# A change to a kernel

A Trainium2 kernel in raw Bass. Each change is traced through the code before it is run; then its result is given, and at the end why.

## The inputs

From the reference program:

~~~python
D_MODEL = 2048
BATCH = 1
SEQ = 512
DEPTH = 1
D_INNER = D_MODEL
GLA_WIDTH = D_INNER // 2
GLA_HEADS = 4
GLA_HEAD_V = GLA_WIDTH // GLA_HEADS
GLA_HEAD_K = GLA_HEAD_V // 2
GLA_KEY_WIDTH = GLA_HEADS * GLA_HEAD_K
GLA_LOWRANK = 16
GLA_TAU = 16.0
HGRN_WIDTH = D_INNER - GLA_WIDTH
HGRN_EXPAND = 128
HGRN_HEADS = HGRN_WIDTH // HGRN_EXPAND
HGRN_HEAD_V = HGRN_WIDTH // HGRN_HEADS
CHUNK = 64
EPS = 1e-6
SPLIT_SIZES = (GLA_KEY_WIDTH, GLA_KEY_WIDTH, GLA_WIDTH, GLA_WIDTH, GLA_LOWRANK,
               HGRN_WIDTH, HGRN_WIDTH, HGRN_WIDTH, HGRN_WIDTH)
D_PROJ = sum(SPLIT_SIZES)
kernel_name = "hymba_gla_hgrn2_parallel_layer"
_drawn_inputs = setup_inputs
def setup_inputs(seed: int = 0) -> dict:
    key = jax.random.key(seed)
    ks = jax.random.split(key, 12)
    f32 = jnp.float32
    x = jax.random.normal(ks[0], (BATCH, SEQ, D_MODEL), f32)
    norm_w = 1.0 + 0.02 * jax.random.normal(ks[1], (DEPTH, D_MODEL), f32)
    w_in = jax.random.normal(ks[2], (DEPTH, D_MODEL, D_PROJ), f32) * D_MODEL ** -0.5
    gla_w_up = jax.random.normal(ks[3], (DEPTH, GLA_LOWRANK, GLA_KEY_WIDTH), f32) * GLA_LOWRANK ** -0.5
    gla_b_up = 0.1 * jax.random.normal(ks[4], (DEPTH, GLA_KEY_WIDTH), f32)
    gla_norm_w = 1.0 + 0.02 * jax.random.normal(ks[5], (DEPTH, GLA_WIDTH), f32)
    hgrn_lb_logits = 0.5 * jax.random.normal(ks[6], (DEPTH + 1, HGRN_WIDTH), f32)
    hgrn_norm_w = 1.0 + 0.02 * jax.random.normal(ks[7], (DEPTH, HGRN_WIDTH), f32)
    w_out = jax.random.normal(ks[8], (DEPTH, D_INNER, D_MODEL), f32) * D_INNER ** -0.5
    final_norm_w = 1.0 + 0.02 * jax.random.normal(ks[9], (D_MODEL,), f32)
    return {"x": x, "norm_w": norm_w, "w_in": w_in, "gla_w_up": gla_w_up,
            "gla_b_up": gla_b_up, "gla_norm_w": gla_norm_w,
            "hgrn_lb_logits": hgrn_lb_logits, "hgrn_norm_w": hgrn_norm_w,
            "w_out": w_out, "final_norm_w": final_norm_w}
def setup_inputs(seed=0):
    import zlib
    import numpy as np
    out = dict(_drawn_inputs(seed))
    spreads = {}
    factors = {'gla_b_up': 3.589, 'gla_norm_w': 7.445, 'hgrn_norm_w': 7.912, 'final_norm_w': 2.786}
    for name, (base, spread) in spreads.items():
        noise = np.random.default_rng([zlib.crc32(name.encode()), seed]).standard_normal(out[name].shape)
        drawn = base * np.exp(spread * noise) if base else spread * noise
        out[name] = __import__('jax').numpy.asarray(drawn.astype(out[name].dtype))
    for name, factor in factors.items():
        out[name] = (out[name] * factor).astype(out[name].dtype)
    return out
~~~

## The kernel

This version passes the check below. Parts that the changes do not touch are left out, as marked.

~~~python
from contextlib import ExitStack
import concourse.bass as bass
from concourse import mybir
ALU = mybir.AluOpType
ACT = mybir.ActivationFunctionType
F32 = mybir.dt.float32
F32R = mybir.dt.float32r
U8 = mybir.dt.uint8
P = 128
T = 512
D = 2048
NT = T // P
KT = D // P
# ... lines 14 to 16 left out
EPS = 1e-6
SCALE = float(P) ** -0.5
GW = 512
PK = 2
NP = KT // PK
RAW, SPL = 2, 4
LEAD = 3
C_GQ, C_GK, C_GV, C_GG = 0, 512, 1024, 2048
C_LR = 3072
C_HQ, C_HF, C_HI, C_HG = 3088, 4112, 5136, 6160
G_V, G_A, G_C, G_D, G_E, G_F, G_END = 0, 2, 4, 8, 10, 14, 18
HP = NP // 2
# ... lines 29 to 36 left out
LN_SHIFT = 2
F_N = G_F * NP
# ... lines 39 to 52 left out
N_SUMS = 2 * NP
# ... lines 54 to 57 left out
QP = 4
NF = NPROD * QP
# ... lines 60 to 64 left out
    def __init__(self, eng, sem, i=0, per=0):
        self.eng, self.sem, self.i, self.per, self.n = eng, sem, i, per, 0
# ... lines 67 to 71 left out
def hymba_kernel(nc, x, norm_w, w_in, gla_w_up, gla_b_up, gla_norm_w, lb_logits, hgrn_norm_w, w_out,
                 final_norm_w, out):
    with ExitStack() as ctx:
# ... lines 75 to 80 left out
        def sem(name):
            return ctx.enter_context(nc.semaphore(name))
        h_hi = sb("h_hi", [P, KT, T], F32R)
        h_lo = sb("h_lo", [P, KT, T], F32R)
        raw = sb("raw", [P, RAW, PK, GW])
        w_hi = sb("w_hi", [P, SPL, PK, GW], F32R)
        w_lo = sb("w_lo", [P, SPL, PK, GW], F32R)
        feat = sb("feat", [P, 24, T])
        val = sb("val", [P, NT, 1024])
# ... lines 90 to 99 left out
        vst = [sb(f"vst{i}", [P, NT, P]) for i in range(2)]
# ... lines 101 to 114 left out
        rsum = sb("rsum", [P, NT])
        rs = sb("rs", [P, 4 * NT])
# ... lines 117 to 119 left out
        t_sum = nc.alloc_sbuf_tensor_at("t_sum", [P, KT // 2, HT], F32, offset=sums_at + 5 * KT * HT * 2)
        y_low = nc.alloc_sbuf_tensor_at("y_low", [P, 2, D], F32, offset=sums_at + 6 * KT * HT * 2)
        fjunk = nc.alloc_sbuf_tensor_at("fjunk", [P, D // 2], F32, offset=place["sq_lo"])
        w_sum = nc.dram_tensor("w_sum", (2, len(XS), QP, P, PK, GW), F32, kind="Internal").ap()
        main = [ps(f"main{c}") for c in range(4)]
        sc = [ps("sc0"), ps("sc1")]
# ... lines 126 to 131 stand in the diff
        mid = kd[:, 0:P]
        ones = kd[:, 0:P]
        sq_hi = lrw.rearrange("p k r -> p (k r)")
        junk = feat[:, 20:24, :].rearrange("p a n -> p (a n)")
        lr_raw = bcum[:, 0:KT * LOWRANK].rearrange("p (k r) -> p k r", k=KT)
        wup = ex[1]
        lr3 = sq_lo
        wup3 = sq_hi
        prow = ex[3]
        y = [y_low[:, 0, :], y_low[:, 1, :], feat[:, 0:4, :].rearrange("p a n -> p (a n)"),
# ... lines 142 to 147 stand in the diff
            t = slice(4 * b, 4 * b + 4)
            g, h = slice(8 + 4 * b, 12 + 4 * b), slice(0, HT)
            late = slice(HT, T)
            at = {"A11": (feat[:, t, h], h_hi[:, t, h], h_lo[:, t, h]),
                  "A12": (feat[:, g, h], h_hi[:, g, h], h_lo[:, g, h]),
                  "A22": (feat[:, g, late], h_hi[:, g, late], h_lo[:, g, late]),
# ... lines 154 to 157 left out
            return at[name]
        def stationary(name, k, a):
            ts, late = slice(a * P, (a + 1) * P), slice(HT + a * P, HT + (a + 1) * P)
            if name in ("S1", "S2", "S4"):
                j = ("S1", "S2", "S4").index(name)
                return s_hi[:, j, k, ts], s_lo[:, j, k, ts]
# ... lines 164 to 175 stand in the diff
        w_added = [sem(f"w_added{i}") for i in range(2 * len(XS))]
        sum_ok, op_hi, op_lo = sem("sum_ok"), sem("op_hi"), sem("op_lo")
        half_done, taken, half_taken = sem("half_done"), sem("taken"), sem("half_taken")
        y_pre, y_left = sem("y_pre"), sem("y_left")
        fn_in = sem("fn_in")
        out_done = sem("out_done")
# ... lines 182 to 187 left out
        xss = sem("xss")
        xn_ok = sem("xn_ok")
# ... lines 190 to 195 left out
        hi_ok, lo_ok, piece_done = sem("hi_ok"), sem("lo_ok"), sem("piece_done")
# ... lines 197 to 200 left out
        nb_ps, nb_ok, nb_ok_act, y_sq = sem("nb_ps"), sem("nb_ok"), sem("nb_ok_act"), sem("y_sq")
        arg_ok, exp_ok, kd_ok = sem("arg_ok"), sem("exp_ok"), sem("kd_ok")
        kT_ps, kT_ok, v_ok = sem("kT_ps"), sem("kT_ok"), sem("v_ok")
        lvl_ok, sc_ps, sc_ok = sem("lvl_ok"), sem("sc_ps"), sem("sc_ok")
        u_ps, s_ok, o_ps = sem("u_ps"), sem("s_ok"), sem("o_ps")
        sq_ok, ms_ps, rstd_ok = sem("sq_ok"), sem("ms_ps"), sem("rstd_ok")
        sq_cut, o_ok = sem("sq_cut"), sem("o_ok")
        yss, yn = sem("yss"), sem("yn")
        def op_count(name, b):
# ... lines 210 to 215 stand in the diff
            kh, nh = BLOCKS[name]
            r0, c0 = (kh * KT // 2 + q * PK) * P, pair * D // 2 + nh * GW
            return w_out[r0:r0 + PK * P, c0:c0 + GW].rearrange("(k p) n -> p k n", p=P)
        def wait_bank(eng, G, c):
            if c < 3:
                eng.wait_ge(full, G * 3 + (c + 1))
            else:
                eng.wait_ge(piece_done, G * NP + NP)
        def ms_bank(nx):
            return sc[0] if nx == 2 else po
        block = ctx.enter_context(nc.Block())
        @block.sync
        def _(sp):
            def group(src, col, G, pieces=range(NP)):
# ... lines 230 to 246 stand in the diff
            group(w_in, C_GV + GW, G_V + 1)
            with sp.Fori(0, 2) as i:
                group(w_in, i * GW + C_GQ, i + G_A)
            with sp.Fori(0, 2) as i:
                group(w_in, i * GW + C_HQ, i * 2 + G_C)
                group(w_in, i * GW + C_HF, i * 2 + (G_C + 1))
            with sp.Fori(0, 2) as i:
                group(w_in, i * GW + C_HI, i + G_D)
            with sp.Fori(0, 2) as i:
                group(w_in, i * GW + C_GG, i + G_E)
            with sp.Fori(0, 2) as i:
                group(w_in, i * GW + C_HG, i + (G_E + 2))
            sp.wait_ge(norm_ok, 16)
            for t in range(2):
                sp.dma_start(y[t], x[t * P:(t + 1) * P, :]).then_inc(x2_in[t], 16)
            for f in range(NF):
                idx, q = f // QP, f % QP
                if idx == 0:
                    sp.wait_ge(lo_ok, F_N + f - RAW + 1)
                    sp.dma_start(raw[:, q % RAW, :, :], weight_piece(*WEIGHTS[0], q)).then_inc(raw_in[q % RAW], 16)
                    continue
                if idx == 1 and q < RAW:
                    sp.wait_ge(lo_ok, F_N + q + RAW + 1)
                elif idx == 1:
                    sp.wait_ge(op_lo, op_count("S4", 0))
                else:
                    sp.wait_ge(lo_ok, F_N + f - QP + 1)
                pair, name = WEIGHTS[idx]
                if name in XS and q == 0:
                    sp.wait_ge(w_added[pair * len(XS) + XS.index(name)], 16 * QP)
                sp.dma_start(wslot(q), weight_piece(pair, name, q)).then_inc(chain_in[q], 16)
                if f in (13, 15):
                    t = f // 2 - 4
                    sp.wait_ge(op_lo, op_count("S4", 1))
                    sp.dma_start(y[t], x[t * P:(t + 1) * P, :]).then_inc(x2_in[t], 16)
                if f == 22:
                    sp.dma_start(fnb, final_norm_w.partition_broadcast(P)).then_inc(fn_in, 16)
            for j, t in enumerate((2, 3, 0, 1)):
                sp.wait_ge(yn, j + 1)
                sp.dma_start(out[t * P:(t + 1) * P, D // 2:], y[t][:, D // 2:]).then_inc(out_done, 16)
                sp.wait_ge(y_left, j + 1)
                sp.dma_start(out[t * P:(t + 1) * P, 0:D // 2], y[t][:, 0:D // 2]).then_inc(out_done, 16)
            sp.wait_ge(out_done, 2 * 16 * NT)
        @block.gpsimd
        def _(pool):
            n = [0]
            def step(ins):
                n[0] += 1
                ins.then_inc(p_step, 1)
                pool.wait_ge(p_step, n[0])
            step(pool.memset(ones, 1.0))
            pool.sem_inc(ones_ok, 1)
# ... lines 299 to 301 left out
            pool.sem_inc(consts, 1)
            step(pool.memset(reset[:, :], 1.0))
            step(pool.memset(reset[:, :].rearrange("p (c n) -> p c n", c=NT)[:, :, 0:1], 0.0))
# ... lines 305 to 311 left out
            for s, mk in zip(LV, maskl):
                m = gdec[:, 0:T // 2]
                step(pool.memset(m, 1.0))
                step(pool.affine_select(out=m, in_=m, compare_op=ALU.is_ge, fill=0.0, base=0,
                                        pattern=[[0, NT], [-2 * s, P // (2 * s)], [0, s]], channel_multiplier=1))
                step(pool.affine_select(out=m, in_=m, compare_op=ALU.is_ge, fill=0.0, base=s - 1,
                                        pattern=[[0, NT], [2 * s, P // (2 * s)], [0, s]], channel_multiplier=-1))
# ... lines 319 to 321 left out
            pool.sem_inc(consts, 1)
            paced = [2 * NP]
# ... lines 324 to 326 left out
            for pair in range(2):
                for j, (name, source) in enumerate(COPIED):
                    for q in range(QP):
# ... lines 330 to 332 left out
                for j, (name, source) in enumerate(ADDED):
                    pool.wait_ge(w_copied[pair * len(XS) + j], 16 * QP)
                    if source in XS:
                        pool.wait_ge(w_added[pair * len(XS) + XS.index(source)], 16 * QP)
                    for q in range(QP):
                        pace()
                        pool.dma_start(w_sum[pair, j, q], weight_piece(pair, source, q), accum_op=ALU.add,
                                       max_dma_last_dim=4 * PK * GW).then_inc(
                            w_added[pair * len(XS) + j], 16)
        @block.tensor
        def _(pe):
            def products(p, c, tokens_stationary):
                s = p % SPL
                cs = slice(c * P, (c + 1) * P)
                for kk in range(PK):
                    k = p * PK + kk
                    if tokens_stationary:
                        pairs = [(h_hi[:, k, cs], w_hi[:, s, kk, :]), (h_hi[:, k, cs], w_lo[:, s, kk, :]),
                                 (h_lo[:, k, cs], w_hi[:, s, kk, :])]
                    else:
                        pairs = [(w_hi[:, s, kk, cs], h_hi[:, k, :]), (w_hi[:, s, kk, cs], h_lo[:, k, :]),
                                 (w_lo[:, s, kk, cs], h_hi[:, k, :])]
                    for j, (a, b) in enumerate(pairs):
                        mm = pe.matmul(main[c][:, :], a, b, start=(k == 0 and j == 0), stop=(k == KT - 1 and j == 2))
                if c == 3:
                    mm.then_inc(piece_done, 1)
                elif p == NP - 1:
                    mm.then_inc(full, 1)
            def group(G, tokens_stationary, tasks=None, pieces=range(NP), before=lambda p: None):
                tasks = tasks or {}
                for p in pieces:
                    before(p)
                    pe.wait_ge(lo_ok, G * NP + (p + 1))
                    for c in range(4):
                        if p == 0:
                            pe.wait_ge(free[c], G * 1)
                        products(p, c, tokens_stationary)
                        for f in tasks.get(4 * p + c, ()):
                            f()
            def by_tile(G, pieces, before=lambda p, c: None, after=lambda p, c: None):
                for c in range(4):
                    for p in pieces:
                        if c == 0:
                            pe.wait_ge(lo_ok, G * NP + (p + 1))
# ... lines 377 to 379 left out
            def head_tasks(H, X, nx, at):
                def transposes():
                    pe.wait_ge(kd_ok, H + 1)
                    for c in range(3):
                        mm = pe.transpose(st[:, c * P:(c + 1) * P], kd[:, c * P:(c + 1) * P], ident[:, :])
                    mm.then_inc(kT_ps, 1)
                def level(l):
                    def f():
# ... lines 388 to 392 left out
                        for c in range(NT):
# ... lines 394 to 407 left out
                def outputs(xx):
                    def f():
# ... lines 410 to 413 left out
                        for c in range(NT):
                            cs = slice(c * P, (c + 1) * P)
                            mm = pe.matmul(po[:, cs], vst[vs(xx)][:, c, :], att[:, cs], start=True, stop=(c == 0))
                            if c:
                                before = slice((c - 1) * P, c * P)
# ... lines 419 to 435 left out
                for l in range(NL):
                    todo.setdefault(at["L"][l], []).append(level(l))
                for xx in range(nx):
                    todo.setdefault(at["U"][xx], []).append(update(xx))
                    todo.setdefault(at["O"][xx], []).append(outputs(xx))
                    todo.setdefault(at["M"][xx], []).append(meansq(xx))
# ... lines 442 to 454 stand in the diff
                        mm = pe.transpose(side[j][:, (k % 4) * P:(k % 4 + 1) * P], xin[:, t, k * P:(k + 1) * P],
# ... lines 456 to 472 stand in the diff
                        transposes(c + 1, half)
            def filler(n):
                for _ in range(n):
                    pe.transpose(main[1][:, 0:P], ident[:, :], ident[:, :])
            def low_rank():
                pe.wait_ge(lrw_ok, 1)
# ... lines 479 to 482 left out
            def parameters():
                pe.wait_ge(par_in, 64)
                pe.transpose(po[:, 0:R_END], prow[0:R_END, 0:P], ident[0:R_END, 0:R_END]).then_inc(par_ps, 1)
            def decay_inputs():
                pe.wait_ge(lr_ok, 1)
                for h, bank in enumerate(side):
# ... lines 489 to 497 stand in the diff
            group(1, True, {8: [low_rank], 16: [decay_inputs]})
            with pe.Fori(0, 2) as i:
                group(i + G_A, False)
            gla_at = dict(slot=0, T=7, L=[9, 11, 12, 14, 15, 17], U=[13, 22], O=[19, 24], M=[22, 27])
            with pe.Fori(0, 2) as i:
                for a in range(2):
# ... lines 504 to 518 left out
            def out_piece(idx, q, halves=(0, 1)):
                bank, name = PRODUCTS[idx]
                for kk in range(PK):
                    k = q * PK + kk
                    for a in halves:
                        hi, lo = stationary(name, k, a)
                        for j, (left, right) in enumerate(((hi, w_hi[:, q, kk, :]), (hi, w_lo[:, q, kk, :]),
                                                           (lo, w_hi[:, q, kk, :]))):
# ... lines 527 to 531 left out
            for idx in range(NPROD):
# ... lines 533 to 538 left out
                for q in range(QP):
                    if q % 2 == 0:
                        pe.wait_ge(op_lo, op_count(name, q // 2))
                    pe.wait_ge(lo_ok, F_N + idx * QP + q + 1)
# ... lines 543 to 547 left out
            for q in range(QP):
                mm = out_piece(NPROD - 1, q, (1,))
            mm.then_inc(half_done, 1)
        @block.scalar
        def _(act):
            step = Steps(act, a_step)
            def split(G, p):
# ... lines 555 to 564 stand in the diff
                        split(G, p)
                    for f in tasks.get(p, ()):
                        f()
                for c in range(4):
                    wait_bank(act, G, c)
                    take(c)
                for f in tasks.get("end", ()):
                    f()
            def head(H, X, nx, slot, q_tile):
                def e(n_arg, dst, src, scale=1.0):
                    act.wait_ge(arg_ok, H * NARG + n_arg)
                    act.activation(dst, src, ACT.Exp, scale=scale).then_inc(exp_ok, 1)
                def decay():
                    m = X - 8
                    r = feat[:, m + T_HF, :]
                    act.activation(gdec[:, :], r, ACT.Ln, bias=lb[:, bass.ds(m, 1)],
                                   scale=oml[:, bass.ds(m, 1)]).then_inc(g_ok, 1)
                    act.activation(r, r, ACT.Identity, bias=oml[:, bass.ds(m, 1)],
                                   scale=noml[:, bass.ds(m, 1)]).then_inc(k_ok, 1)
# ... lines 584 to 588 left out
                def values():
                    for xx in range(nx):
                        col = (X + xx) * P if nx == 2 else (X - 8) * P
                        act.activation(vst[xx if nx == 2 else slot][:, :, :], val[:, :, bass.ds(col, P)],
                                       ACT.Copy).then_inc(v_ok, 1)
# ... lines 594 to 597 left out
                def keys():
                    act.wait_ge(kT_ps, H + 1)
                    act.activation(kdT[:, :], st[:, 0:3 * P], ACT.Copy).then_inc(kT_ok, 1)
                def take(xx):
                    def f():
                        act.wait_ge(o_ps, X + (xx + 1))
                        act.activation(feat[:, q_tile + xx, :], po[:, :], ACT.Copy)
                        act.activation(sq_hi, po[:, :], ACT.Square).then_inc(o_ok, 1)
                        act.wait_ge(o_ok, X + (xx + 1))
                        act.activation(po[:, :], po[:, :], ACT.Square).then_inc(sq_ok, 1)
                    return f
                def rstd():
                    act.wait_ge(ms_ps, H + 1)
                    ms = ms_bank(nx)
                    act.activation(ms[:, :], ms[:, :], ACT.Ln, bias=cst[:, 0:1],
                                   scale=2.0 ** -LN_SHIFT / (P * nx)).then_inc(ln_ok, 1)
                    act.wait_ge(ln_ok, H + 1)
                    act.activation(ms[:, :], ms[:, :], ACT.Exp, bias=cst[:, 1:2], scale=-0.5).then_inc(rstd_ok, 1)
# ... lines 616 to 624 stand in the diff
                step(act.activation(rs[:, t:t + 1], rs[:, t:t + 1], ACT.Sqrt, bias=cst[:, 2:3], scale=1.0 / D))
                act.sem_inc(xss, 1)
            def highs(t, js=range(4)):
                for j in js:
# ... lines 629 to 645 stand in the diff
            highs(2)
            squares(3)
            for a in range(2):
                act.dma_start(wup[a * LOWRANK:(a + 1) * LOWRANK, :], gla_w_up).then_inc(up_in, 16)
            highs(3)
            act.dma_start(prow[R_LOG:R_BUP, 0:P], lb_logits).then_inc(par_in, 16)
# ... lines 652 to 655 left out
            step(act.activation(lrw[:, :, 0:LOWRANK], lr_raw, ACT.Copy))
            act.sem_inc(lrw_hi, 1)
            act.preload_act_table_set(LNEXP)
            def bounds():
                act.wait_ge(lb_arg, 1)
                step(act.activation(lbt[:, :], lbt[:, :], ACT.Exp))
                act.sem_inc(lb_e, 1)
            def low_rank():
# ... lines 664 to 666 left out
                act.activation(lr3[0:n, :], st[0:n, :], ACT.Copy)
                act.activation(lr3[2 * n:3 * n, :], st[0:n, :], ACT.Copy)
                act.activation(wup3[n:2 * n, :], wup[0:n, :], ACT.Copy)
                act.activation(wup3[0:n, :], wup[0:n, :], ACT.Copy).then_inc(lr_hi, 1)
            def decays():
                for h, bank in enumerate(side):
# ... lines 673 to 676 left out
                    step(act.activation(t, bank[:, :], ACT.Abs, bias=par[:, R_BUP + h:R_BUP + h + 1]))
                    step(act.activation(t, t, ACT.Exp, scale=-1.0))
                    step(act.activation(t, t, ACT.Ln, bias=cst[:, 3:4]))
                    act.sem_inc(z_abs, 1)
            def store(tile, scale=1.0, func=ACT.Copy):
                def f(c):
                    act.activation(feat[:, tile(c), :], main[c][:, :], func, scale=scale).then_inc(free[c], 1)
# ... lines 684 to 700 left out
            def hg_pair(m, more=True):
# ... lines 702 to 710 left out
                if not (isinstance(m, int) and m == 0):
# ... lines 712 to 714 left out
            def silu(c):
                act.activation(main[c][:, :], main[c][:, :], ACT.Silu).then_inc(gate_ok, 1)
# ... lines 717 to 726 left out
            def high(name, b):
                def f():
# ... lines 729 to 734 left out
                    act.activation(hi, value, ACT.Copy).then_inc(op_hi, 1)
                return f
            group(G_E + 3, {1: [high("S1", 0)], 2: [high("A11", 0), high("S3", 0)], 3: [high("S2", 0)],
                            4: [high("A11", 1), high("S3", 1)], 6: [high("A12", 0), high("A22", 0)],
                            7: [high("S4", 0)]}, silu)
            def out_split(f):
                if f >= NF:
# ... lines 742 to 748 stand in the diff
                src = raw[:, q % RAW, :, :] if idx == 0 else wslot(q)
                act.activation(w_hi[:, q, :, :], src, ACT.Copy).then_inc(hi_ok, 1)
            def out_squares(t, cols, j, need):
                def f():
                    act.wait_ge(taken, need + 1)
                    step(act.activation(fjunk[:, 0:cols.stop - cols.start], y[t][:, cols], ACT.Square,
                                        accum_out=rs[:, 4 * t + j:4 * t + j + 1]))
                    act.sem_inc(yss, 1)
                return f
            p0, p1, p2 = slice(0, D // 2), slice(D // 2, D), slice(D // 2 + GW, D)
            def last_squares(t):
                def f():
# ... lines 761 to 764 left out
                    cols = p1 if t >= 2 else slice(D // 2, D // 2 + GW)
                    step(act.activation(fjunk[:, 0:cols.stop - cols.start], y[t][:, cols], ACT.Square,
                                        accum_out=rs[:, 4 * t + 2:4 * t + 3]))
                    act.sem_inc(ysum, 1)
                return f
            def root(t, j):
                def f():
                    last = rs[:, 4 * t + 2:4 * t + 3]
                    act.wait_ge(y_pre, j + 1)
                    step(act.activation(last, last, ACT.Sqrt, bias=rsum[:, t:t + 1], scale=1.0 / D))
                    act.sem_inc(yrt, 1)
                return f
            def scaled(t, j):
                def f():
                    act.wait_ge(y_fn, j + 1)
                    act.activation(y[t][:, p0], y[t][:, p0], ACT.Copy,
                                   scale=rs[:, 4 * t + 2:4 * t + 3]).then_inc(y_left, 1)
# ... lines 782 to 795 left out
                scaled(t, t + 2)()
        @block.vector
        def _(dve):
            step = Steps(dve, v_step)
            def split(G, p):
                q = p + LEAD
# ... lines 802 to 808 stand in the diff
                    if p >= first:
                        split(G, p)
                    for f in tasks.get(p, ()):
                        f()
                for c in range(4):
                    wait_bank(dve, G, c)
                    take(c)
                for f in tasks.get("end", ()):
                    f()
            def head(H, X, nx, slot, q_tile, k_tile, g_tile):
# ... lines 819 to 833 left out
                def scale(l):
# ... lines 835 to 840 left out
                    dve.tensor_tensor(keys, kh, ek, ALU.mult)
                    dve.tensor_tensor(ql[l % 2][:, 0:T // 2].rearrange("p (b s) -> p b s", s=s), qh, eq,
                                      ALU.mult).then_inc(lvl_ok, 1)
                def scores(l):
# ... lines 845 to 847 left out
                    dve.sem_inc(sc_seen, 1)
                    if l == 0:
                        dve.copy_predicated(
                            att[:, :].rearrange("p (c n) -> p c n", c=NT),
                            mask0[:, :].rearrange("p (o n) -> p o n", o=1).to_broadcast([P, NT, P]),
                            sc[0][:, :].rearrange("p (c n) -> p c n", c=NT)).then_inc(sc_ok, 1)
                    elif l < NL - 1:
                        s, m = LV[l - 1], KEYS[l]
                        _, a = halves(att[0:m, :], s)
                        got = sc[l % 2][0:m, 0:T // 2].rearrange("p (b s) -> p b s", s=s)
                        dve.copy_predicated(a, maskl[l - 1][0:m, :].rearrange("p (b s) -> p b s", s=s),
                                            got).then_inc(sc_ok, 1)
                    else:
                        s = P // 2
                        _, a = halves(att[0:s, :], s)
                        got = sc[l % 2][0:s, 0:T // 2].rearrange("p (b s) -> p b s", s=s)
                        dve.tensor_copy(a, got).then_inc(sc_ok, 1)
                def args():
                    if nx == 1:
                        dve.wait_ge(g_ok, X - 7)
                    dve.tensor_tensor_scan(bcum[:, :], reset[:, :], gdec[:, :] if nx == 1 else feat[:, g_tile, :],
                                           0.0, ALU.mult, ALU.add).then_inc(arg_ok, 1)
                def ends():
                    dve.wait_ge(arg_ok, H * NARG + 1)
                    bc = bcum[:, :].rearrange("p (c n) -> p c n", c=NT)[:, 0:3, :]
# ... lines 873 to 875 left out
                    dve.tensor_tensor(mid, b4[:, :, 1], b4[:, :, 2], ALU.add).then_inc(mid_ok, 1)
                    dve.wait_ge(mid_ok, H + 1)
                    dve.scalar_tensor_tensor(out=ex[0][:, :].rearrange("p (b r) -> p b r", r=4),
                                             in0=mid.rearrange("p (b o) -> p b o", o=1).to_broadcast([P, P, 4]),
                                             scalar=-0.5, in1=b4, op0=ALU.mult, op1=ALU.add).then_inc(arg_ok, 1)
                def early():
# ... lines 882 to 885 left out
                    dve.tensor_tensor(kd[:, :], k[:, 0:3 * P], ex[2][:, 0:3 * P], ALU.mult).then_inc(kd_ok, 1)
                    arg(1)
                    dve.wait_ge(exp_ok, H * NEXP + 2)
                    dve.tensor_tensor(qe[slot][:, :], q[:, P:T], ex[3][:, 0:3 * P], ALU.mult)
                    dve.tensor_copy(dec[:, :], ex[3][:, 0:2 * P].rearrange("p (c n) -> p c n", c=2)[:, :, P - 1])
                    dve.wait_ge(exp_ok, H * NEXP + 3)
                    dve.tensor_tensor(kl[0][:, :], k, ex[1][:, :], ALU.mult)
                    dve.wait_ge(exp_ok, H * NEXP + 4)
                    dve.tensor_tensor(ql[0][:, :], q, ex[0][:, :], ALU.mult).then_inc(lvl_ok, 1)
                    arg(2)
                def states(xx):
                    def f():
                        dve.wait_ge(u_ps, X + (xx + 1))
                        dve.tensor_copy(state[:, 0:P], st[:, 0:P]).then_inc(s_step, 1)
                        for c in (1, 2):
                            dve.wait_ge(s_step, (X + xx) * 2 + c)
                            dve.scalar_tensor_tensor(out=state[:, c * P:(c + 1) * P], in0=state[:, (c - 1) * P:c * P],
                                                     scalar=dec[:, c - 1:c], in1=st[:, c * P:(c + 1) * P],
                                                     op0=ALU.mult, op1=ALU.add).then_inc(s_step if c == 1 else s_ok, 1)
# ... lines 905 to 910 left out
                def norm():
                    dve.wait_ge(rstd_ok, H + 1)
                    for xx in range(nx):
                        o = feat[:, q_tile + xx, :]
                        dve.scalar_tensor_tensor(out=o, in0=o, scalar=par[:, bass.ds(X + (R_GNW + xx), 1)],
                                                 in1=ms_bank(nx)[:, :], op0=ALU.mult, op1=ALU.mult).then_inc(norm_ok, 1)
                def of(f):
                    return lambda l: lambda: f(l)
                return dict(args=args, ends=ends, early=early, norm=norm, states=states, cut=cut, arg=of(arg),
                            scale=of(scale), scores=of(scores))
            for j, v in enumerate((EPS * 2.0 ** -LN_SHIFT, -0.5 * LN_SHIFT * LN2, EPS, 1.0)):
                step(dve.memset(cst[:, j:j + 1], v))
            dve.sem_inc(cst_ok, 1)
            dve.wait_ge(ones_ok, 1)
            dve.tensor_copy(ones_r[:, :], ones).then_inc(onesr_ok, 1)
            def normalise(t, half):
                h = slice(half * D // 2, (half + 1) * D // 2)
                if half == 0:
                    dve.wait_ge(xss, t + 1)
                    step(dve.reciprocal(rs[:, t:t + 1], rs[:, t:t + 1]))
                dve.scalar_tensor_tensor(out=xin[:, t, h], in0=xin[:, t, h], scalar=rs[:, t:t + 1], in1=nwb[:, h],
                                         op0=ALU.mult, op1=ALU.mult).then_inc(xn_ok, 1)
            def lows(t, js=range(4)):
                for j in js:
                    dve.wait_ge(xt_hi, 4 * t + j + 1)
                    h = (slice(None), slice(4 * j, 4 * j + 4), slice(t * P, (t + 1) * P))
                    dve.tensor_tensor(h_lo[h], side[j][:, :].rearrange("p (a n) -> p a n", a=4), h_hi[h],
                                      ALU.subtract).then_inc(xt_lo, 1)
            for j in range(2):
# ... lines 940 to 957 stand in the diff
                normalise(t, 1)
                lows(t)
            dve.wait_ge(lrw_hi, 1)
            step(dve.tensor_tensor(lrw[:, :, LOWRANK:], lr_raw, lrw[:, :, 0:LOWRANK], ALU.subtract))
            dve.sem_inc(lrw_ok, 1)
            def values(half):
                def f(c):
                    dve.tensor_copy(val[:, c, bass.ds(half * GW, GW)], main[c][:, :]).then_inc(free[c], 1)
# ... lines 966 to 973 left out
            dve.sem_inc(lb_arg, 1)
            dve.wait_ge(lb_e, 1)
            step(dve.tensor_tensor(oml[:, :], lbt[:, 0:HG_H], lbt[:, HG_H:2 * HG_H], ALU.add))
            step(dve.reciprocal(oml[:, :], oml[:, :]))
            step(dve.tensor_tensor(lb[:, :], lbt[:, 0:HG_H], oml[:, :], ALU.mult))
            step(dve.tensor_scalar(oml[:, :], lb[:, :], -1.0, 1.0, ALU.mult, ALU.add))
            step(dve.tensor_scalar(noml[:, :], lb[:, :], 1.0, -1.0, ALU.mult, ALU.add))
            step(dve.tensor_scalar(lb[:, :], lb[:, :], LB_MIN, None, ALU.max))
            dve.wait_ge(consts, 2)
            def decays():
                for h, bank in enumerate(side):
                    dve.wait_ge(z_abs, h + 1)
                    step(dve.tensor_scalar(gdec[:, :], bank[:, :], par[:, R_BUP + h:R_BUP + h + 1], 0.0, ALU.add,
# ... lines 987 to 989 left out
                    dve.sem_inc(z_ok, 1)
                    step(dve.tensor_scalar(g, g, 1.0 / TAU, G_MIN, ALU.mult, ALU.max))
# ... lines 992 to 999 left out
            def gla_steps(H):
                h = head(H, H * 2, 2, 0, H * 2, H * 2 + 1, H + T_GA)
                ar, sl, cp = h["arg"], h["scale"], h["scores"]
# ... lines 1003 to 1010 left out
            def hg_pair(m, more=True):
                hs = [hg_head(m, u) for u in range(3 if more else 2)]
                todo = {}
                for u in range(2):
                    h, nxt, z = hs[u], hs[u + 1:u + 2], 4 * u
                    ar, sl, cp = h["arg"], h["scale"], h["scores"]
# ... lines 1017 to 1022 left out
            def gates(e):
                def f(c):
# ... lines 1025 to 1027 left out
                    dve.tensor_tensor(o, o, main[c][:, :], ALU.mult).then_inc(free[c], 1)
# ... lines 1029 to 1041 left out
            def summed(name, b):
                t, g = slice(4 * b, 4 * b + 4), slice(8 + 4 * b, 12 + 4 * b)
                a11, a21, a12, a22 = feat[:, t, 0:HT], feat[:, t, HT:T], feat[:, g, 0:HT], feat[:, g, HT:T]
                def f():
# ... lines 1046 to 1057 left out
                    else:
                        dve.wait_ge(sum_ok, sum_count("S2", b))
                        dve.wait_ge(op_hi, op_count("A12", b))
                        dve.tensor_tensor(a12, a11, a12, ALU.add).then_inc(sum_ok, 1)
# ... lines 1062 to 1066 left out
            def out_split(f):
                if f >= NF:
                    return
                idx, q = f // QP, f % QP
                src = raw[:, q % RAW, :, :] if idx == 0 else wslot(q)
                dve.wait_ge(hi_ok, F_N + f + 1)
                dve.tensor_tensor(w_lo[:, q, :, :], src, w_hi[:, q, :, :], ALU.subtract).then_inc(lo_ok, 1)
            def take(idx):
                def f():
                    dve.wait_ge(piece_done, F_N + (idx + 1) * QP)
                    if idx:
                        dve.wait_ge(taken, idx)
                    for half, quarter, sign in TAKES[idx]:
                        for a in range(2):
                            t = 2 * half + a
                            if idx < 8:
                                dve.wait_ge(x2_in[t], 16)
                            o = y[t][:, quarter * GW:(quarter + 1) * GW]
                            mm = dve.tensor_tensor(o, o, banks[PRODUCTS[idx][0]][a][:, :],
                                                   ALU.add if sign > 0 else ALU.subtract)
                    mm.then_inc(taken, 1)
                return f
            p0, p1, p2 = slice(0, D // 2), slice(D // 2, D), slice(D // 2 + GW, D)
            pq = slice(D // 2, D // 2 + GW)
            def weigh(t, cols, n):
                def f():
                    dve.wait_ge(fn_in, 16)
                    dve.wait_ge(yss, n)
                    step(dve.tensor_tensor(y[t][:, cols], y[t][:, cols], fnb[:, cols], ALU.mult))
                return f
            def pre(t, n):
                def f():
                    dve.wait_ge(yss, n)
                    a = rs[:, 4 * t:4 * t + 1]
                    if t < 2:
                        step(dve.tensor_tensor(a, a, rs[:, 4 * t + 1:4 * t + 2], ALU.add))
                    step(dve.tensor_scalar(rsum[:, t:t + 1], a, 1.0 / D, EPS, ALU.mult, ALU.add))
                    dve.sem_inc(y_pre, 1)
                return f
            def last_take(t):
                dve.wait_ge(half_done, t + 1)
                dve.wait_ge(taken, NPROD - 1)
                dve.tensor_tensor(y[t][:, pq], y[t][:, pq], banks["X"][t][:, :], ALU.add).then_inc(half_taken, 1)
            def last_weigh(t, j, cols):
                def f():
                    dve.wait_ge(ysum, j + 1)
                    step(dve.tensor_tensor(y[t][:, cols], y[t][:, cols], fnb[:, cols], ALU.mult))
                return f
            def inverse(t, j):
                def f():
                    last = rs[:, 4 * t + 2:4 * t + 3]
                    dve.wait_ge(yrt, j + 1)
                    step(dve.reciprocal(last, last))
                    dve.sem_inc(y_fn, 1)
                return f
            def scaled(t):
                def f():
                    dve.tensor_scalar(y[t][:, p1], y[t][:, p1], rs[:, 4 * t + 2:4 * t + 3], None,
                                      ALU.mult).then_inc(yn, 1)
# ... lines 1126 to 1132 left out
            for f in range(LEAD, NF + LEAD):
                out_split(f)
                if f >= QP + LEAD and (f - LEAD) % QP == 0:
                    take((f - LEAD) // QP - 1)()
# ... lines 1137 to 1143 left out
def kernel(x, norm_w, w_in, gla_w_up, gla_b_up, gla_norm_w, hgrn_lb_logits, hgrn_norm_w, w_out, final_norm_w):
# ... lines 1145 to 1147 left out
    given = {
        "x": np.asarray(x).reshape(T, D), "norm_w": np.asarray(norm_w).reshape(D),
        "w_in": np.asarray(w_in)[0], "gla_w_up": np.asarray(gla_w_up)[0],
# ... lines 1151 to 1161 left out
    args["out"] = nc.dram_tensor("out_y", (T, D), F32, kind="ExternalOutput").ap()
    hymba_kernel(nc, **args)
    r = run_bass_kernel_spmd(nc, [arrays], core_ids=[0])
    return r.results[0]["out_y"].reshape(1, T, D)
~~~

## The check

Each version is built for the chip and then run in the instruction-level simulator with its race detector on. The run must end, and the outputs must be finite and agree with the reference within bounds. A version can fail by a data race, a semaphore race, a deadlock, NaN or inf, wrong values, a read of memory that it has not written, or a refusal by the build. The simulator fills memory that was never written with NaN and refuses most reads of bytes that still belong to an earlier tile. The race detector takes semaphore waits and drains, with what follows from them, as order. Queue order serves between TensorE's matmuls and transposes, except in the row-tile case below; on another engine it does not order a compute instruction's write after an earlier compute instruction's read, whatever the distance. It also counts as data races, when nothing orders them, two engines on one PSUM bank and 32-partition quadrant, reads included; two matmuls from different row tiles of one tiling mode into one bank and quadrant; and two Pool instructions in which different Q7 cores both read or both write the same 16 partitions, the cores being counted from each operand's start partition. A wait on an engine's compute instruction covers its earlier compute instructions. Most reads of SBUF or PSUM bytes last written under another tensor's name are refused, padding included.

## Change 1, to the kernel above

~~~diff
--- before.py
+++ after.py
@@ -126,6 +126,7 @@
         po = ps("po")
         st = ps("st")
         side = [sc[0], sc[1], po, st]
+        halves_of_row = (slice(0, D // 2), slice(D // 2, D))
         xin = feat[:, 0:16, :].rearrange("p (t a) n -> p t (a n)", t=NT)
         nwb = feat[:, 16:20, :].rearrange("p a n -> p (a n)")
         nrow = val[0:1, 0:2, :].rearrange("p a n -> p (a n)")
@@ -142,6 +143,8 @@
              feat[:, 4:8, :].rearrange("p a n -> p (a n)")]
         fnb = feat[:, 12:16, :].rearrange("p a n -> p (a n)")
         banks = {"X": main[0:2], "Y": main[2:4], "Z": sc, "W": [po, st]}
+        def first_slot(q):
+            return val[:, q, :].rearrange("p (a n) -> p a n", a=PK)
         def wslot(q):
             return raw[:, q, :, :] if q < RAW else feat[:, 8 + 2 * (q - RAW):10 + 2 * (q - RAW), :]
         def operand(name, b):
@@ -164,12 +167,15 @@
             kt = k + KT // 2 if name in ("A12", "A22") else k
             ts = late if name in ("A22", "S3") else ts
             return h_hi[:, kt, ts], h_lo[:, kt, ts]
+        xq_ok = sem("xq_ok")
+        x_rest, x_half, x_pre = sem("x_rest"), sem("x_half"), sem("x_pre")
         x_in = [sem(f"x_in{t}") for t in range(NT)]
-        nw_in = sem("nw_in")
+        nw_in, nwb_in = sem("nw_in"), sem("nwb_in")
         par_in = sem("par_in")
         lr_in = sem("lr_in")
         up_in = sem("up_in")
         raw_in = [sem(f"raw_in{s}") for s in range(RAW)]
+        first_in = [sem(f"first_in{i}") for i in range(2)]
         x2_in = [sem(f"x2_in{t}") for t in range(NT)]
         chain_in = [sem(f"chain_in{q}") for q in range(QP)]
         w_copied = [sem(f"w_copied{i}") for i in range(2 * len(XS))]
@@ -210,6 +216,10 @@
             return OPERANDS.index((name, b)) + 1
         def sum_count(name, b):
             return SUMS.index((name, b)) + 1
+        def landed(n):
+            return first_in[n - RAW] if isinstance(n, int) and n in (2, 3) else raw_in[n % RAW]
+        def weight_slot(n):
+            return first_slot(n) if isinstance(n, int) and n in (2, 3) else raw[:, n % RAW, :, :]
         def weight_piece(pair, name, q):
             if name in XS:
                 return w_sum[pair, XS.index(name), q]
@@ -230,17 +240,19 @@
                 for p in pieces:
                     n = NP * G + p
                     s = p % RAW
-                    if not (isinstance(n, int) and n < RAW):
+                    if not (isinstance(n, int) and n < QP):
                         sp.wait_ge(lo_ok, n - RAW + 1)
                     rows = src[p * PK * P:(p + 1) * PK * P, bass.ds(col, GW)]
-                    sp.dma_start(raw[:, s, :, :], rows.rearrange("(k p) n -> p k n", p=P)).then_inc(raw_in[s], 16)
+                    sp.dma_start(weight_slot(n), rows.rearrange("(k p) n -> p k n", p=P)).then_inc(landed(n), 16)
             sp.dma_start(nrow, norm_w.rearrange("(o n) -> o n", o=1)).then_inc(nw_in, 16)
             def x_tile(t):
                 sp.dma_start(xin[:, t, :], x[t * P:(t + 1) * P, :]).then_inc(x_in[t], 16)
-            x_tile(0)
-            group(w_in, C_GV, G_V, range(0, 2))
+            for h, got in zip(halves_of_row, (x_in[0], x_rest)):
+                sp.dma_start(xin[:, 0, h], x[0:P, h]).then_inc(got, 16)
+            group(w_in, C_GV, G_V, range(0, 3))
             x_tile(1)
-            group(w_in, C_GV, G_V, range(2, 4))
+            sp.dma_start(nwb[:, D // 2:], norm_w[D // 2:].partition_broadcast(P)).then_inc(nwb_in, 16)
+            group(w_in, C_GV, G_V, range(3, 4))
             x_tile(2)
             x_tile(3)
             group(w_in, C_GV, G_V, range(4, NP))
@@ -442,13 +454,16 @@
                 return todo
             pe.wait_ge(ones_ok, 1)
             pe.wait_ge(nw_in, 16)
-            for j in range(4):
+            for j in range(2):
                 pe.matmul(main[j][:, :], ones[0:1, :], nrow[:, j * 512:(j + 1) * 512], start=True,
                           stop=True).then_inc(nb_ps, 1)
             pe.wait_ge(consts, 1)
             def transposes(t, half):
-                pe.wait_ge(xn_ok, 2 * t + half + 1)
+                if t or half:
+                    pe.wait_ge(xn_ok, 2 * t + half + 1)
                 for j in (2 * half, 2 * half + 1):
+                    if not (t or half):
+                        pe.wait_ge(xq_ok, j + 1)
                     if t:
                         pe.wait_ge(xt_lo, 4 * (t - 1) + j + 1)
                     for k in range(4 * j, 4 * j + 4):
@@ -456,17 +471,14 @@
                                           ident[:, :])
                     mm.then_inc(xt_ps, 1)
             def before(p, c):
-                if p == 0 and c % 2 == 0:
-                    pe.wait_ge([nb_ok, nb_ok_act][c // 2], 2)
                 if p % 2 == 0:
                     pe.wait_ge(xt_lo, 4 * c + p // 2 + 1)
             def after(p, c):
                 if c == 0:
-                    if p == 1:
+                    if p == 2:
                         transposes(0, 1)
+                    if p == 3:
                         transposes(1, 0)
-                        filler(6)
-                    if p == 3:
                         transposes(1, 1)
                 elif p == 1 and c < 3:
                     for half in range(2):
@@ -489,9 +501,9 @@
                     pe.matmul(bank[:, :], wup3[0:6 * LOWRANK, h * P:(h + 1) * P], lr3[0:6 * LOWRANK, :],
                               start=True, stop=True).then_inc(z_ps, 1)
             pe.wait_ge(nb_ok, 2)
+            filler(10)
+            transposes(0, 0)
             filler(4)
-            transposes(0, 0)
-            filler(8)
             by_tile(0, range(HP), before, after)
             pe.wait_ge(xt_lo, KT)
             group(0, True, {31: [parameters]}, range(HP, NP))
@@ -555,10 +567,14 @@
                 q = p + LEAD
                 if isinstance(G, int) and G * NP + q >= G_END * NP:
                     return
-                act.wait_ge(raw_in[q % RAW], G * (NP // RAW * 16) + 16 * (q // RAW + 1))
+                if isinstance(G, int) and G == 0 and q < QP:
+                    act.wait_ge(landed(q), 16)
+                else:
+                    act.wait_ge(raw_in[q % RAW], G * (NP // RAW * 16) + 16 * (q // RAW))
                 if not (isinstance(G, int) and G * NP + q < SPL):
                     act.wait_ge(piece_done, G * NP + (q - SPL + 1))
-                act.activation(w_hi[:, q % SPL, :, :], raw[:, q % RAW, :, :], ACT.Copy).then_inc(hi_ok, 1)
+                act.activation(w_hi[:, q % SPL, :, :], weight_slot(q if isinstance(G, int) and G == 0 else q + QP),
+                               ACT.Copy).then_inc(hi_ok, 1)
             def group(G, tasks, take, first=0):
                 for p in range(NP):
                     if p >= first:
@@ -616,9 +632,6 @@
                 return dict(decay=decay, early=early, values=values, level=level, keys=keys, take=take, rstd=rstd)
             act.preload_act_table_set("sqrt_and_others")
             act.wait_ge(cst_ok, 1)
-            def broadcast(j):
-                act.wait_ge(nb_ps, j + 1)
-                act.activation(nwb[:, j * 512:(j + 1) * 512], main[j][:, :], ACT.Copy).then_inc(nb_ok_act, 1)
             def squares(t):
                 act.wait_ge(x_in[t], 16)
                 step(act.activation(junk, xin[:, t, :], ACT.Square, accum_out=rs[:, t:t + 1]))
@@ -629,17 +642,24 @@
                     act.wait_ge(xt_ps, 4 * t + j + 1)
                     act.activation(h_hi[:, 4 * j:4 * j + 4, t * P:(t + 1) * P],
                                    side[j][:, :].rearrange("p (a n) -> p a n", a=4), ACT.Copy).then_inc(xt_hi, 1)
-            squares(0)
+            def first_squares():
+                for i, h in enumerate(halves_of_row):
+                    act.wait_ge((x_in[0], x_rest)[i], 16)
+                    acc = rs[:, NT:NT + 1] if i == 0 else rs[:, 0:1]
+                    step(act.activation(junk[:, h], xin[:, 0, h], ACT.Square, accum_out=acc))
+                    act.sem_inc(x_half, 1)
+                act.wait_ge(x_pre, 1)
+                step(act.activation(rs[:, 0:1], rs[:, 0:1], ACT.Sqrt, bias=rsum[:, 0:1], scale=1.0 / D))
+                act.sem_inc(xss, 1)
+            first_squares()
             split(0, -3)
-            broadcast(2)
             highs(0, [0])
-            broadcast(3)
             split(0, -2)
             highs(0, [1])
+            split(0, -1)
             squares(1)
-            split(0, -1)
+            split(0, 0)
             highs(0, [2, 3])
-            split(0, 0)
             highs(1)
             squares(2)
             act.dma_start(lr_raw, w_in[:, C_LR:C_LR + LOWRANK].rearrange("(k p) r -> p k r", p=P)).then_inc(lr_in, 16)
@@ -742,7 +762,7 @@
                     return
                 idx, q = f // QP, f % QP
                 if idx == 0:
-                    act.wait_ge(raw_in[q % RAW], 16 * (F_N // RAW + q // RAW + 1))
+                    act.wait_ge(raw_in[q % RAW], 16 * (F_N // RAW + q // RAW))
                 else:
                     act.wait_ge(chain_in[q], 16 * idx)
                 act.wait_ge(piece_done, F_N + f - SPL + 1)
@@ -802,7 +822,8 @@
                 if isinstance(G, int) and G * NP + q >= G_END * NP:
                     return
                 dve.wait_ge(hi_ok, G * NP + (q + 1))
-                dve.tensor_tensor(w_lo[:, q % SPL, :, :], raw[:, q % RAW, :, :], w_hi[:, q % SPL, :, :],
+                dve.tensor_tensor(w_lo[:, q % SPL, :, :],
+                                  weight_slot(q if isinstance(G, int) and G == 0 else q + QP), w_hi[:, q % SPL, :, :],
                                   ALU.subtract).then_inc(lo_ok, 1)
             def group(G, tasks, take, first=0):
                 for p in range(NP):
@@ -940,18 +961,29 @@
                 dve.wait_ge(nb_ps, j + 1)
                 dve.tensor_copy(nwb[:, j * 512:(j + 1) * 512], main[j][:, :]).then_inc(nb_ok, 1)
             dve.wait_ge(nb_ok, 2)
-            normalise(0, 0)
+            dve.wait_ge(x_half, 1)
+            step(dve.tensor_scalar(rsum[:, 0:1], rs[:, NT:NT + 1], 1.0 / D, EPS, ALU.mult, ALU.add))
+            dve.sem_inc(x_pre, 1)
+            dve.wait_ge(xss, 1)
+            step(dve.reciprocal(rs[:, 0:1], rs[:, 0:1]))
+            def first_quarter(j):
+                q = slice(j * GW, (j + 1) * GW)
+                dve.scalar_tensor_tensor(out=xin[:, 0, q], in0=xin[:, 0, q], scalar=rs[:, 0:1], in1=nwb[:, q],
+                                         op0=ALU.mult, op1=ALU.mult).then_inc(xq_ok, 1)
+            first_quarter(0)
             split(0, -3)
             lows(0, [0])
+            first_quarter(1)
+            dve.sem_inc(xn_ok, 1)
             split(0, -2)
-            dve.wait_ge(nb_ok_act, 2)
+            lows(0, [1])
+            split(0, -1)
+            dve.wait_ge(nwb_in, 16)
             normalise(0, 1)
-            lows(0, [1])
+            split(0, 0)
             normalise(1, 0)
-            split(0, -1)
+            normalise(1, 1)
             lows(0, [2, 3])
-            split(0, 0)
-            normalise(1, 1)
             lows(1)
             for t in (2, 3):
                 normalise(t, 0)
~~~

### Trace

1. Hunks in order.
 - `halves_of_row`: two column slices of a 2048-wide row.
 - `first_slot(q)`: `val[:, q, :]` viewed as [P, 2, 512].
 - New semaphores `xq_ok`, `x_rest`, `x_half`, `x_pre`, `nwb_in`, `first_in[0..1]`.
 - `landed(n)`, `weight_slot(n)`: pieces 2 and 3 go to `val` rows 2 and 3, all others to `raw[n % 2]`.
 - SP: the no-wait limit rises from 2 to 4 pieces; x tile 0 comes in two halves; the right half of `nwb` comes by broadcast DMA.
 - PE: two norm broadcasts instead of four, `xq_ok` waits, moved transposes and fillers, bank waits dropped from `before`.
 - ACT: `split` counts and sources, `broadcast` removed, `first_squares`, new order, `out_split` count.
 - DVE: `split` source, `rsum` and root steps, `first_quarter`, new order.

2. Can a weight load overwrite a slot still in use? Pieces 0, 1 fill `raw[0]`, `raw[1]`; 2, 3 fill `val` rows 2, 3, none with an earlier load. Piece 4 goes to `raw[0]` after `lo_ok >= 3`, which covers piece 0's subtraction, itself after `hi_ok >= 1`. Piece 5 waits for 4, piece 6 waits for 5 and replaces piece 4. Piece 115 waits for 114 and replaces 113. Each wait reaches the slot's previous reader.

3. Do the `raw_in` counts fit? `raw_in[0]` takes pieces 0, 4, 6, 8: 16, 32, 48, 64. ACT waits `16 * (q // RAW)`: q=4 gives 32, q=6 gives 48, q=8 gives 64. For G=1, q=3 the wait is 64+16=80; `raw_in[1]` has had 1, 5, 7, 9, 11, so 80. With `F_N` = 112, `split` at G=13, q=8 waits 832+64=896, which is the 56th load of slot 0. `out_split(3)` waits 16*(56+1)=912; piece 115 is slot 1's 57th load. Each next load on a semaphore is issued only after an earlier split, so two loads never share an unfinished count. The Trainium skill's DMA page warns of exactly that sharing, and the `lo_ok` waits prevent it.

4. Do ACT and DVE read the slot that SP filled? For G=0, `weight_slot(q)` gives `val` rows at q=2, 3. For other G, q is at least 3, so q+4 is at least 7: always `raw`, with the same parity. Both engines use the same expression.

5. In the loops SP calls `landed(n)` with `n = NP * G + p` and G made from a loop variable. Is `raw_in[n % RAW]` a usable list index there? The old code indexed with `s = p % RAW`, an integer. Now the modulo is of 8*(i+2)+p; its value is always p % 2, but whether the expression reduces to a Python integer is behaviour of the builder that no printed line settles. The stride of 8 is even, so the value is right whenever the index is accepted. This remains the open risk of a refusal at build.

6. Is `val` free for early weights? `nrow` is `val[0:1, 0:2, :]`, rows 0 and 1; the slots are rows 2 and 3. Later `values` writes `val[:, c, ...]` on DVE. DVE queue order does not order that write after its earlier read, but it follows `wait_bank`, and PE reaches the count of `full` or `piece_done` waited for there only after `lo_ok` covers all pieces of the group. ACT's reads precede `lo_ok` through `hi_ok`. Both reads are ordered, and the tensor name is the same.

7. Norm weight: `nb_ps` reaches 2; DVE copies `main[0]`, `main[1]` into `nwb[:, 0:1024]`, and PE waits `nb_ok >= 2` before `filler(10)` writes `main[1]`. `main[2]` and `main[3]` lose their broadcast together with ACT's reader, so dropping the `nb_ok_act` waits leaves nothing unguarded. The right half is DMA'd to disjoint columns, and `dve.wait_ge(nwb_in, 16)` stands before `normalise(0, 1)`, the first use. That DMA follows pieces 0 to 2 and `x_tile(1)`, none of which waits.

8. Root of tile 0: ACT waits `x_in[0]`, squares half 0 into `rs[:, 4:5]`, stepped, `x_half`=1. `rs` has 16 columns, so column 4 exists. DVE waits `x_half >= 1`, sets `rsum[:, 0:1]` = ss0/D + EPS, stepped, raises `x_pre`. ACT's second half waits `x_rest` and accumulates into column 0; after `x_pre` comes sqrt(ss1/D + rsum). That is the same value as before. DVE takes the reciprocal after `xss >= 1`. `squares(1)` then makes `xss` 2, as `normalise(1, 0)` needs. ACT's wait on DVE closes no circle: DVE first needs `ones_ok`, `nb_ps`, `nb_ok` and `x_half`, none of which waits for `x_pre`.

9. `first_quarter(0)` overwrites `xin` columns 0:512 after `xss`, so after ACT's reads. PE's `transposes(0, 0)` waits `xq_ok` 1, then 2. Between them DVE does `lows(0, [0])`, needing `xt_hi` 1, from ACT after `split(0, -3)`, needing `xt_ps` 1, raised inside the j loop. PE can raise it with only the first quarter, so there is no deadlock.

10. `xn_ok`: does the bare `sem_inc` signal unfinished data? It may run before `first_quarter(1)` completes, but nothing waits for 1 any more. `transposes(0, 1)` waits 2, which needs the increment attached to `normalise(0, 1)`; tile 1 needs 3 and 4. The counts line up.

11. First `by_tile` trip, c=0. p=0 needs `lo_ok` 1, `xt_lo` 1; p=2 needs `lo_ok` 3, `xt_lo` 2. DVE issues splits -3, -2, -1 and lows 0, 1 before anything depending on `transposes(0, 1)`, which follows p=2. p=3 needs `lo_ok` 4: DVE's `split(0, 0)` needs `nwb_in` and ACT's `split(0, 0)`, which stands ahead of `highs(0, [2, 3])`. Then `transposes(1, 0)` needs `xn_ok` 3 and `xt_lo` 1, 2; `transposes(1, 1)` needs `xn_ok` 4 and `xt_lo` 3, 4, reached by `lows(0, [2, 3])` after `xt_ps` 4. Middle trip c=1: `xt_lo >= 5` comes from `lows(1)`. Tile 3 keeps its old order.

12. Banks: `transposes(1, ...)` rewrite `side[j]` only after `xt_lo >= j + 1`, which covers DVE's read and, through `xt_hi`, ACT's. `filler(4)` after `transposes(0, 0)` is PE into `main[1]`, ahead of the first `start` matmul of `by_tile` in that bank, on the same queue. The inner lines of `by_tile` are left out.

13. Operands: the new squares, `tensor_scalar` and `scalar_tensor_tensor` all use SBUF with full partitions. `junk` is rewritten on ACT only after stepped instructions. Late reuse of `rs` column 4 and `rsum` column 0 lies behind long semaphore chains.

14. Weighing: no race, deadlock or wrong count appears in the printed lines. The riskiest new memory access is `val` rows 2, 3 as weight slots, closed by `wait_bank` ahead of `values`. The only doubt is the list index from a loop expression in step 5, which rests on the builder. The forecast is a pass, with a build refusal as the main alternative.

Verdict before the run: it passes the check (chance of passing: 66 in 100).

### Result

The version passed the check.

## Why change 1 passed

A near version failed with a semaphore race:

~~~text
SemaphoreRace: Activation (I-4526) waits for semaphore $113 raw_in0 >= 16, which can be met by SP (I-60) (incremented it to 16) and also by SP (I-62) (incremented it to 32): on hardware the wait may pass after either.
~~~

From that version to this one:

~~~diff
--- before.py
+++ after.py
@@ -176,4 +176,5 @@
         up_in = sem("up_in")
         raw_in = [sem(f"raw_in{s}") for s in range(RAW)]
+        first_in = [sem(f"first_in{i}") for i in range(2)]
         x2_in = [sem(f"x2_in{t}") for t in range(NT)]
         chain_in = [sem(f"chain_in{q}") for q in range(QP)]
@@ -216,4 +217,6 @@
         def sum_count(name, b):
             return SUMS.index((name, b)) + 1
+        def landed(n):
+            return first_in[n - RAW] if isinstance(n, int) and n in (2, 3) else raw_in[n % RAW]
         def weight_slot(n):
             return first_slot(n) if isinstance(n, int) and n in (2, 3) else raw[:, n % RAW, :, :]
@@ -241,10 +244,10 @@
                         sp.wait_ge(lo_ok, n - RAW + 1)
                     rows = src[p * PK * P:(p + 1) * PK * P, bass.ds(col, GW)]
-                    sp.dma_start(weight_slot(n), rows.rearrange("(k p) n -> p k n", p=P)).then_inc(raw_in[s], 16)
+                    sp.dma_start(weight_slot(n), rows.rearrange("(k p) n -> p k n", p=P)).then_inc(landed(n), 16)
             sp.dma_start(nrow, norm_w.rearrange("(o n) -> o n", o=1)).then_inc(nw_in, 16)
             def x_tile(t):
                 sp.dma_start(xin[:, t, :], x[t * P:(t + 1) * P, :]).then_inc(x_in[t], 16)
-            for h, landed in zip(halves_of_row, (x_in[0], x_rest)):
-                sp.dma_start(xin[:, 0, h], x[0:P, h]).then_inc(landed, 16)
+            for h, got in zip(halves_of_row, (x_in[0], x_rest)):
+                sp.dma_start(xin[:, 0, h], x[0:P, h]).then_inc(got, 16)
             group(w_in, C_GV, G_V, range(0, 3))
             x_tile(1)
@@ -565,5 +568,8 @@
                 if isinstance(G, int) and G * NP + q >= G_END * NP:
                     return
-                act.wait_ge(raw_in[q % RAW], G * (NP // RAW * 16) + 16 * (q // RAW + 1))
+                if isinstance(G, int) and G == 0 and q < QP:
+                    act.wait_ge(landed(q), 16)
+                else:
+                    act.wait_ge(raw_in[q % RAW], G * (NP // RAW * 16) + 16 * (q // RAW))
                 if not (isinstance(G, int) and G * NP + q < SPL):
                     act.wait_ge(piece_done, G * NP + (q - SPL + 1))
@@ -757,5 +763,5 @@
                 idx, q = f // QP, f % QP
                 if idx == 0:
-                    act.wait_ge(raw_in[q % RAW], 16 * (F_N // RAW + q // RAW + 1))
+                    act.wait_ge(raw_in[q % RAW], 16 * (F_N // RAW + q // RAW))
                 else:
                     act.wait_ge(chain_in[q], 16 * idx)
~~~

The change could most easily break at the raised limit `n < QP`. SP now issues pieces 0 to 3 with no `lo_ok` wait between them, where the earlier kernel made pieces 2 and 3 wait on `lo_ok`.

`landed(n)` keeps this right. Pieces 0 and 1 signal `raw_in[0]` and `raw_in[1]`, while pieces 2 and 3 signal `first_in[0]` and `first_in[1]`. The next load on `raw_in[0]` is piece 4, behind `lo_ok` 3. That follows piece 0's subtraction, and so ACT's wait for piece 0.

The near version used `.then_inc(raw_in[s], 16)`, so pieces 0 and 2 both raised `raw_in0` unordered. Its message names two SP increments, to 16 and to 32, and an ACT wait for 16. I-60 and I-62 are likely pieces 0 and 2, and I-4526 the wait in `split(0, -3)`.

The rule comes from the message, and the Trainium skill's DMA page agrees: two DMAs in flight must not share one semaphore on which a wait counts only one of them, because early engine completions of one can fill the other's count. On a chip the near version could read a slot not fully landed (not run).

Because pieces 2 and 3 left `raw_in`, both wait formulas lose their `+ 1`.

The trace in hindsight. Step 3 decided it. Its counts recompute: 80 at G=1, q=3; 896 as the 56th load of slot 0; 912 as the 57th of slot 1. Its "two loads never share an unfinished count" is the near version's fault, closed. It credits the `lo_ok` waits; for pieces 2 and 3 the separate `first_in` semaphores, noted in step 1, do that work. Step 14 ranked the `val` slots riskiest, though the near version broke at the semaphores.



The pass settles step 5's doubt: the builder accepts `raw_in[n % RAW]` with a loop expression. Step 12 rested on left-out `by_tile` lines, as it said; the pass shows no fault there in the simulator.

To carry over. When a change lets more DMAs start before any wait, check that no two in flight share a semaphore on which a wait counts only one of them, and recount every later wait on a semaphore that lost some loads.
